# A change to a kernel

A Trainium2 kernel in Tile. Each change is traced through the code before it is run; then its result is given, and at the end why.

## The inputs

From the reference program:

~~~python
D_MODEL = 1024
BATCH = 1
SEQ = 1024
DEPTH = 1
N_META = 16
CHUNK = 128
META_PAD = CHUNK - N_META
RET_HEADS = 4
RET_DK = 128
RET_DV = 256
ATT_HEADS = 8
ATT_GROUPS = 2
ATT_HD = 128
WINDOW = 128
ROPE_THETA = 10000.0
EPS = 1e-6
NEG_INF = -1e30
RET_QK = RET_HEADS * RET_DK
RET_V = RET_HEADS * RET_DV
ATT_Q = ATT_HEADS * ATT_HD
ATT_KV = ATT_GROUPS * ATT_HD
IN_SPLIT = (RET_QK, RET_QK, RET_V, RET_V, ATT_Q, ATT_KV, ATT_KV, ATT_Q, D_MODEL, D_MODEL)
D_IN = 2 * RET_QK + 2 * RET_V + 2 * ATT_Q + 2 * ATT_KV + 2 * D_MODEL
kernel_name = "hybrid_retention_swa_encoder_block"
_drawn_inputs = setup_inputs
def setup_inputs(seed: int = 0) -> dict:
    key = jax.random.key(seed)
    ks = jax.random.split(key, 12)
    f32 = jnp.float32
    nrm = jax.random.normal
    base_decay = jnp.log(2.0 ** (5.0 + jnp.arange(RET_HEADS, dtype=f32)) - 1.0)
    return {
        "x": nrm(ks[0], (BATCH, SEQ, D_MODEL), f32),
        "meta_tokens": nrm(ks[1], (N_META, D_MODEL), f32),
        "pre_norm_w": 1.0 + 0.02 * nrm(ks[2], (DEPTH, D_MODEL), f32),
        "w_in": nrm(ks[3], (DEPTH, D_MODEL, D_IN), f32) * D_MODEL ** -0.5,
        "ret_decay_fwd": base_decay[None] + 0.1 * nrm(ks[4], (DEPTH, RET_HEADS), f32),
        "ret_decay_bwd": base_decay[None] + 0.1 * nrm(ks[5], (DEPTH, RET_HEADS), f32),
        "ret_norm_w": 1.0 + 0.02 * nrm(ks[6], (DEPTH, RET_V), f32),
        "w_ret_branch": nrm(ks[7], (DEPTH, RET_V, D_MODEL), f32) * RET_V ** -0.5,
        "attn_sink": 0.5 * nrm(ks[8], (DEPTH, ATT_HEADS), f32),
        "w_attn_branch": nrm(ks[9], (DEPTH, ATT_Q, D_MODEL), f32) * ATT_Q ** -0.5,
        "w_out": nrm(ks[10], (DEPTH, D_MODEL, D_MODEL), f32) * D_MODEL ** -0.5,
        "post_norm_w": 1.0 + 0.02 * nrm(ks[11], (DEPTH, D_MODEL), f32),
    }
def setup_inputs(seed=0):
    import zlib
    import numpy as np
    out = dict(_drawn_inputs(seed))
    spreads = {}
    factors = {}
    for name, (base, spread) in spreads.items():
        noise = np.random.default_rng([zlib.crc32(name.encode()), seed]).standard_normal(out[name].shape)
        drawn = base * np.exp(spread * noise) if base else spread * noise
        out[name] = __import__('jax').numpy.asarray(drawn.astype(out[name].dtype))
    for name, factor in factors.items():
        out[name] = (out[name] * factor).astype(out[name].dtype)
    return out
~~~

## The kernel

This version passes the check below. Parts that the changes do not touch are left out, as marked.

~~~python
from contextlib import ExitStack
import concourse.bass as bass
import concourse.tile as tile
from concourse import mybir
from concourse._compat import with_exitstack
F32 = mybir.dt.float32
R = mybir.dt.float32r
AF = mybir.ActivationFunctionType
ALU = mybir.AluOpType
D = 1024
SEQ = 1024
NM = 16
T = NM + SEQ
P = 128
KT = D // P
NB = SEQ // P
NH = 4
EPS = 1e-6
SCALE = 128 ** -0.5
PIECES = [(0, 272), (272, 528), (528, 784), (784, 1040)]
HALVES = [(16, 528), (528, 1040)]
MW = 416
LEFT = 48
FILL = (9, 9, 7, 7, 7, 7, 6, 6), (7,) * 8, (7, 6, 6, 6, 6, 6, 6, 5), (5, 5, 5, 5, 5, 5, 8)
PRE = {u: (2, 3) if u > 5 else (2,) for u in range(2, 14)}
U_QK, U_V, U_G = 0, 4, 8
U_AK, U_AV, U_AQ, U_AG = 12, 13, 14, 18
U_GR, U_GA = 22, 26
def cols(c):
    return (0, NM) if c == 0 else (NM + P * (c - 1), NM + P * c)
@with_exitstack
def block_kernel(ctx: ExitStack, tc: tile.TileContext, x0, xT, x, meta, w_in, w_rb, w_ab, w_out, post_w,
                 rope, tab, out):
    nc = tc.nc
    PSUM = bass.MemoryType.PSUM
    keep = ctx.enter_context(tc.tile_pool(name="keep", bufs=1))
    edge = ctx.enter_context(tc.tile_pool(name="edge", bufs=1, side="right"))
    w_stack = ExitStack()
    wp = w_stack.enter_context(tc.tile_pool(name="wp", bufs=1, side="right"))
    ps = ctx.enter_context(tc.tile_pool(name="ps", bufs=1, reuse_waits="tile", space=PSUM))
    dram = ctx.enter_context(tc.tile_pool(name="dram", bufs=1, space=bass.MemoryType.DRAM))
    banks = {"pj": 3, "p1": 2, "p2": 2, "p3": 1}
    def bank(tag, name):
        return ps.tile([P, 512], F32, tag=tag, bufs=banks[tag], name=name)
    pj, p1, p2, p3 = ((lambda name, tag=tag: bank(tag, name)) for tag in banks)
    oTr_d = dram.tile([KT, P, SEQ], F32, tag="oTr", name="oTr_d")
    oTa_d = dram.tile([KT, P, SEQ], F32, tag="oTa", name="oTa_d")
    rows_d = dram.tile([T], F32, tag="rows", name="rows_d")
    mx_d = dram.tile([KT, P, SEQ], F32, tag="mx", name="mx_d")
    tg_d = dram.tile([2 * KT, P, SEQ], F32, tag="tg", name="tg_d")
    e_d = {(u, p): dram.tile([P, 512], F32, tag=f"e{u}{p}", name=f"e{u}_{p}") for u in PRE for p in PRE[u]}
    xs_d = [dram.tile([4, P, 2, 512], F32, tag=f"xs{i}", name=f"xs{i}") for i in range(2)]
    pre_d = {n: [dram.tile([P, 4, 512], F32, tag=f"pre{n}{s}", name=f"pre{n}{s}") for s in range(2)]
             for n in ("T1", "T2", "T3", "T4")}
    latest = []
    def mm3(o, ah, al, bh, bl, first, last, free_group=False):
        kw = {"skip_group_check": True} if free_group else {}
        nc.tensor.matmul(o, ah, bh, start=first, stop=False, **kw)
        nc.tensor.matmul(o, al, bh, start=False, stop=False, **kw)
        latest[:] = [nc.tensor.matmul(o, ah, bl, start=False, stop=last, **kw).ins]
        return latest[0]
    def follow(*ins):
        st = ExitStack()
        for i in ins:
            st.enter_context(tc.issue_after(i))
        return st
    def pool_hi(o, i):
        return nc.gpsimd.tensor_scalar(o, i, 1.0, 1.0, op0=ALU.mult, op1=ALU.mult).ins
    def dve_lo(o, i, hi):
        return nc.vector.tensor_tensor(o, i, hi.bitcast(F32), ALU.subtract).ins
    vec = keep.tile([P, 2 * KT], F32, name="vec")
    nsink = edge.tile([P, 24], F32, name="nsink")[:, 0:4]
    dtab = keep.tile([P, 28], F32, name="dtab")
    rcol = keep.tile([P, 9], F32, name="rcol")
    rbc = keep.tile([P, T], F32, name="rbc")
    rnw = keep.tile([P, KT], F32, name="rnw")
    mhalf = keep.tile([P, 40], F32, name="mhalf")
    nc.vector.memset(mhalf, -0.5)
    def fetch_w(src, u):
        raw = [keep.tile([P, 4, 256], F32, tag="wr", bufs=2, name=f"wr{u}_{s}") for s in range(2)]
        for s, t in enumerate(raw):
            asked[:] = [nc.sync.dma_start(t, src[u, :, 4 * s:4 * s + 4, :]).ins]
        return raw
    asked = []
    def halves_w(u):
        hi, lo = [], []
        def split(t, act):
            h, l = (wp.tile([P, 4, 256], R, tag=f"w{x}", bufs=4, name=f"w{x}{u}_{len(hi)}") for x in "hl")
            if act:
                nc.scalar.copy(h, t)
            else:
                pool_hi(h, t)
            hi.append(h)
            lo.append(l)
            return dve_lo(l, t, h)
        return split, ((lambda k, a, b: hi[k // 4][:, k % 4, a:b]), (lambda k, a, b: lo[k // 4][:, k % 4, a:b]))
    def load_w(src, u, act=False):
        split, w = halves_w(u)
        for t in fetch_w(src, u):
            split(t, act)
        return w
    big = [keep.tile([P, KT, LEFT + T], R, name=f"big{s}") for s in range(2)]
    xh, xl = ([b[:, k, LEFT:LEFT + T] for k in range(KT)] for b in big)
    def proj(w, m0, a, b, name):
        wh, wl = w
        t = pj(name)
        for k in range(KT):
            mm3(t[:, 0:b - a], wh(k, m0, m0 + P), wl(k, m0, m0 + P), xh[k][:, a:b], xl[k][:, a:b],
                k == 0, k == KT - 1, True)
            if k < KT - 1:
                yield
        return t
    xm = wp.tile([P, KT, 32 + NM], R, name="xm")
    nc.vector.memset(xm.bitcast(F32), 0.0)
    def pack_meta():
        for i in range(2):
            for s in range(2):
                t = nc.vector.tensor_copy(xm[:, 4 * i:4 * i + 4, 32 * s:32 * s + NM],
                                          big[s][:, 4 * i:4 * i + 4, LEFT:LEFT + NM].bitcast(F32))
        return t.ins
# ... lines 121 to 137 left out
    ra = ra_stack.enter_context(tc.tile_pool(name="ra", bufs=1, reuse_waits="tile"))
    ident = ra.tile([P, P], F32, name="ident")
    cr = ra.tile([P, T], F32, name="cr")
    sr = ra.tile([P, T], F32, name="sr")
    def rope_late(t, a, b, o, nm):
        n = b - a
        m = ra.tile([P, 512], F32, tag="m", bufs=4, name=f"m_{nm}")
        nc.vector.tensor_tensor(m[:, 0:n], t[:, 0:n], sr[:, a:b], ALU.mult)
        nc.vector.tensor_tensor(o[:, 0:n], t[:, 0:n], cr[:, a:b], ALU.mult)
        for r in (0, 64):
            nc.gpsimd.dma_start(o[64 - r:128 - r, 0:n], m[r:r + 64, 0:n], accum_op=ALU.add)
    def rope_evac(t, a, b, o, nm):
        n = b - a
        m1, m2 = (ra.tile([P, 512], F32, tag="m", bufs=4, name=f"m{i}_{nm}") for i in (1, 2))
        nc.vector.tensor_tensor(m1[:, 0:n], t[:, 0:n], cr[:, a:b], ALU.mult)
        nc.vector.tensor_tensor(m2[64:128, 0:n], t[0:64, 0:n], sr[0:64, a:b], ALU.mult)
        rot = nc.vector.tensor_tensor(m2[0:64, 0:n], t[64:128, 0:n], sr[64:128, a:b], ALU.mult).ins
        nc.gpsimd.tensor_tensor(o[:, 0:n], m1[:, 0:n], m2[:, 0:n], ALU.add)
        return rot
    DT = ra.tile([P, NH, P], F32, name="DT")
    tabt = ra.tile([P, MW], F32, tag="tb", bufs=1, name="tabt")
    warm = ra.tile([P, 1], F32, name="warm")
    lg = ra.tile([P, 8], F32, name="lg")
    sumsq, ms, r2 = (ra.tile([P, 9], F32, name=n) for n in ("sumsq", "ms", "r2"))
    qd = ra.tile([P, 2 * NH, NB], F32, name="qd")
    kdr = ra.tile([P, 2 * NH, 9], F32, name="kdr")
    ra.tile([P, 56], F32, name="space_ra")
    nc.vector.memset(warm, 0.0)
    def exponentials(dect):
        v = nc.vector
        v.memset(ecst, 2.718281828459045)
        v.tensor_scalar(neg, dect, -1.0, None, op0=ALU.mult)
        v.tensor_scalar(lg, dect, 0.0, None, op0=ALU.min)
        return v.tensor_tensor(na, dect, neg, ALU.min).ins
    def decays():
        v = nc.vector
        v.tensor_scalar(e2, e, 2.0, None, op0=ALU.add)
        v.reciprocal(e2, e2)
        v.tensor_tensor(s_, e, e2, ALU.mult)
        v.tensor_tensor(ss, s_, s_, ALU.mult)
        return v.tensor_scalar(acc, ss, 1.0 / 17, None, op0=ALU.mult).ins
    def decay_series(js):
        for j in js:
            t = nc.vector.scalar_tensor_tensor(acc, acc, 1.0 / j, ss, op0=ALU.add, op1=ALU.mult)
        return t.ins
    def decay_exponents(idx):
        v = nc.vector
        v.scalar_tensor_tensor(acc, acc, 1.0, s_, op0=ALU.add, op1=ALU.mult)
        v.scalar_tensor_tensor(lg, acc, -2.0, lg, op0=ALU.mult, op1=ALU.add)
        v.tensor_tensor(ex[:, 0:16].rearrange("p (a b c) -> p a b c", a=2, b=2),
                        lg.rearrange("p (b c) -> p b c", b=2).unsqueeze(1).to_broadcast([P, 2, 2, 4]),
                        idx[:, 0:4].rearrange("p (a b) -> p a b", a=2).unsqueeze(3).to_broadcast([P, 2, 2, 4]), ALU.mult)
        v.tensor_scalar(ex[:, 16:20], lg[:, 0:4], idx[:, 4:5], None, op0=ALU.mult)
        return v.tensor_scalar(ex[:, 20:28], lg, float(P), None, op0=ALU.mult).ins
    def decay_columns():
        nc.gpsimd.tensor_tensor(dtab, ecst, ex, ALU.pow)
    def decay_table(hs):
        for h in hs:
            t = ra.tile([P, P], F32, tag="rw", bufs=3, name=f"dd{h}")
            nc.vector.tensor_scalar(t, tabt[:, 2 * P:3 * P], lg[:, 4 + h:5 + h], None, op0=ALU.mult)
            nc.vector.scalar_tensor_tensor(t, tabt[:, P:2 * P], lg[:, h:h + 1], t, op0=ALU.mult, op1=ALU.add)
            nc.scalar.activation(DT[:, h], t, AF.Exp)
    qk = {}
    def evac_qk0(*pieces):
        if 0 not in qk:
            qk[0] = [], ra.tile([P, 4, 272], F32, tag="kp", bufs=2, name="kr0")
        q, kt = qk[0]
        for i in pieces:
# ... lines 206 to 208 left out
            else:
                o = ra.tile([P, 512], F32, tag="q", bufs=6, name=f"qr0_{i}")
# ... lines 211 to 213 left out
    with tc.tile_pool(name="setup", bufs=1, reuse_waits="tile") as st:
        neg, na, e, e2, s_, ss, acc = (st.tile([P, 8], F32, name=n) for n in (
            "neg", "na", "e", "e2", "s_", "ss", "acc"))
        ecst, ex = (st.tile([P, 32], F32, name=n)[:, 0:28] for n in ("ecst", "ex"))
        head = st.tile([P, 40 + T], F32, name="head")
        dect, idx = head[:, 16:24], head[:, 24:29]
        xr = [head[:, 40:]] + [st.tile([P, T], F32, tag="xr", bufs=KT - 1, name=f"xr{k}") for k in range(1, KT)]
        wt = [], []
        raws = []
        for i in range(2):
            raws.append(keep.tile([P, 4, 256], F32, tag="wr", bufs=2, name=f"wr0_{i}"))
            for j, lst in enumerate(wt):
                lst.append(wp.tile([P, 4, 256], R, tag="wl" if j else "wh", bufs=4, name=f"w0_{i}_{j}"))
        wp.tile([P, 16], F32, name="space_w")
        def w0_part(k0, k1):
            v = tuple(t[k0 // 4][:, k0 % 4:k0 % 4 + k1 - k0] for t in (raws, wt[0], wt[1]))
            nc.sync.dma_start(v[0], w_in[U_QK, :, k0:k1, :])
            if k0 == 4:
                nc.scalar.copy(v[1], v[0])
            else:
                raised[k0] = pool_hi(v[1], v[0])
            return lambda: dve_lo(v[2], v[0], v[1])
        raised = {}
        nc.scalar.dma_start(head[:, 0:568], x0[:, 0:568])
# ... lines 238 to 250 left out
        nc.sync.dma_start(tabt[:, 0:3 * P], tab[:, MW:])
        w0 = tuple((lambda k, a, b, l=l: l[k // 4][:, k % 4, a:b]) for l in wt)
        idle = pj("idle")
        zeros = xm.rearrange("p k e -> p (k e)")
# ... lines 255 to 258 left out
        def qk0_mm(k):
            for m0, a, b, o in outs:
                mm3(o[:, 0:b - a], w0[0](k, m0, m0 + P), w0[1](k, m0, m0 + P), xh[k][:, a:b], xl[k][:, a:b],
                    k == 0, k == KT - 1)
        between = {1: lambda: third(), 2: decays, 3: lambda: fifth(), 4: lambda: decay_series((15, 13, 11, 9)),
                   5: lambda: decay_series((7, 5, 3)), 6: lambda: decay_exponents(idx)}
        done = None
        for k in range(KT):
# ... lines 267 to 296 left out
        for c in range(9):
            a, b = cols(c)
            t = st.tile([P, D if c < 7 else T], F32, tag="xn" if c < 7 else "xr", bufs=7 if c < 7 else KT - 1,
# ... lines 300 to 308 left out
        vmeta0 = ra.tile([P, 272], F32, tag="ak", bufs=2, name="vmeta0")[0:NM, 0:256]
        first = [projT(wv0, 0, "pv0_0", vmeta0), projT(wv0, 1, "pv0_1"), projT(wv0, 2, "pv0_2")]
    ra.tile([P, 32], F32, name="space_q")
# ... lines 312 to 325 left out
    def load_mask():
        mask.append(ra.tile([P, MW], F32, tag="tb", bufs=1, name="mask"))
        nc.sync.dma_start(mask[0], tab[:, 0:MW])
    def row_factors():
        nc.sync.dma_start(rows_d[0:NM].unsqueeze(1), rcol[0:NM, 0:1])
        nc.sync.dma_start(rows_d[NM:T].rearrange("(c p) -> p c", p=P), rcol[:, 1:9])
        nc.sync.dma_start(rbc, rows_d.partition_broadcast(P))
    def turn_factors(a, b):
        for t in (cr, sr):
            nc.vector.tensor_tensor(t[:, a:b], t[:, a:b], rbc[:, a:b], ALU.mult)
    def kd_(i, c, n):
        return kdr[0:n, i, c:c + 1]
    def qdf(h, c):
        return qd[:, h, c - 1:c]
    def qdb(h, c):
        return qd[:, NH + h, c - 1:c]
    def cdf(h):
        return dtab[:, 20 + h:21 + h]
    def cdb(h):
        return dtab[:, 24 + h:25 + h]
    va_stack = ExitStack()
    va = va_stack.enter_context(tc.tile_pool(name="va", bufs=1, reuse_waits="tile"))
    vah = va.tile([P, NB, 256], R, name="vah")
    vm = va.tile([P, 256], R, name="vm")
    vmt = va.tile([NM, 256], F32, name="vmt")
    r_stack = ExitStack()
    rp = r_stack.enter_context(tc.tile_pool(name="rp", bufs=1, reuse_waits="tile"))
    rp.tile([P, 48], F32, name="space_v")
    def space(name, n):
        if name not in spaces:
            spaces.append(name)
            rp.tile([P, n], F32, name=name)
    spaces = []
    def gen_qk(h):
        w = load_w(w_in, U_QK + h)
        q, kt = [], ra.tile([P, 4, 272], F32, tag="kp", bufs=2, name=f"kr{h}")
        qk[h] = (q, kt)
        for i, (a, b) in enumerate(PIECES):
            t = yield from proj(w, P, a, b, f"pk{h}_{i}")
            rope_late(t, a, b, kt[:, i], f"k{h}_{i}")
            yield
        for i, (a, b) in enumerate(HALVES):
            t = yield from proj(w, 0, a, b, f"pq{h}_{i}")
            o = ra.tile([P, 512], F32, tag="q", bufs=6, name=f"qr{h}_{i}")
# ... lines 370 to 373 left out
    def retention(h, fill, begin=lambda: None):
# ... lines 375 to 379 left out
        vmeta = rp.tile([NM, 256], F32, tag="vmeta", bufs=2, name=f"vmeta{h}")
# ... lines 381 to 383 left out
        def qs(ts, c):
            return ts[(c - 1) // 4][:, P * ((c - 1) % 4):P * ((c - 1) % 4) + P]
        def ksl(c):
            if c == 0:
                return kt[:, 0, 0:NM]
            i = (c - 1) // 2
            o = P * ((c - 1) % 2) + (NM if i == 0 else 0)
            return kt[:, i, o:o + P]
        def stage1(c):
            n = NM if c == 0 else P
            pv = first.pop(0) if first else projT(wv, c, f"pv{h}_{c}", vmeta)
            vh = rp.tile([P, 256], R, tag="vh", bufs=4, name=f"vh{h}_{c}")
            vl = rp.tile([P, 256], R, tag="vl", bufs=4, name=f"vl{h}_{c}")
# ... lines 397 to 404 left out
            for d in ("f", "b"):
# ... lines 406 to 410 left out
                a = rp.tile([P, P], R, tag="kh" + d, bufs=2, name=f"kh{d}{h}_{c}")
                b = rp.tile([P, P], R, tag="kl" + d, bufs=2, name=f"kl{d}{h}_{c}")
# ... lines 413 to 417 left out
            if c > 0:
                sd = rp.tile([P, P], F32, tag="sd", bufs=3, name=f"sd{h}_{c}")
                a = rp.tile([P, P], R, tag="sh", bufs=3, name=f"sh{h}_{c}")
                b = rp.tile([P, P], R, tag="sl", bufs=3, name=f"sl{h}_{c}")
# ... lines 422 to 426 left out
        def split_state(sr_, nm):
            space("space_S", 48)
            a = rp.tile([P, 256], R, tag="Sh", bufs=2, name=f"Sh{nm}")
            b = rp.tile([P, 256], R, tag="Sl", bufs=2, name=f"Sl{nm}")
            state["S"] = pool_hi(a, sr_)
            dve_lo(b, sr_, a)
            return a, b
        def stage2(c):
# ... lines 435 to 445 left out
            if "f" in kd:
                a, b = kd["f"]
                mm3(pk[:, 0:256], a[0:n], b[0:n], vh[0:n], vl[0:n], True, True)
                new = rp.tile([P, 256], F32, tag="S", bufs=2, name=f"Sf{h}_{c}")
# ... lines 450 to 462 left out
        kvb = [None] + [rp.tile([P, 256], F32, tag="kvb", bufs=NB - 1, name=f"kvb{h}_{c}") for c in range(1, NB)]
        op = [rp.tile([P, 256], F32, tag="op", bufs=NB, name=f"op{h}_{c}") for c in range(NB)]
        for i in range(2):
            qh.append(rp.tile([P, 512], R, tag="qh", bufs=2, name=f"qh{h}_{i}"))
            ql.append(rp.tile([P, 512], R, tag="ql", bufs=2, name=f"ql{h}_{i}"))
# ... lines 468 to 496 left out
        def finish(c):
# ... lines 498 to 501 left out
            if c % 2 == 0:
                ost[0] = rp.tile([P, 2, 256], F32, tag="ost", bufs=2, name=f"ost{h}_{c}")
# ... lines 504 to 510 left out
        for c in range(NB, 0, -1):
            o = op[c - 1]
            if c > 1:
                nxt = kvb[c - 1]
                if c < NB:
                    nxt = rp.tile([P, 256], F32, tag="S", bufs=2, name=f"Sb{h}_{c}")
# ... lines 517 to 524 left out
            bs = rp.tile([P, 6], F32, tag="bs", bufs=2, name=f"bs{h}_{c}")
            mv = rp.tile([P, 2], F32, tag="mv", bufs=2, name=f"mv{h}_{c}")
            rs = rp.tile([P, 1], F32, tag="rs", bufs=2, name=f"rs{h}_{c}")
            nc.vector.bn_stats(bs, o)
            nc.vector.bn_aggr(mv, bs)
            near = nc.vector.tensor_scalar(rs, mv[:, 1:2], EPS, None, op0=ALU.add).ins
            nc.gpsimd.tensor_tensor(rs, rs, mhalf[:, 0:1], ALU.pow)
            state["n", c] = lambda o=o, mv=mv, rs=rs: nc.vector.tensor_scalar(o, o, mv[:, 0:1], rs, op0=ALU.subtract,
                                                                              op1=ALU.mult)
            if c < NB:
                with tc.issue_after(near):
                    state["n", c + 1]()
            if c < 8:
# ... lines 538 to 545 left out
        state["n", 1]()
        pend.extend([lambda: finish(2), lambda: finish(1)])
    def filler(gens):
        def it():
            for g in gens:
                yield from g
        i = it()
        def fill(n=1):
            for _ in range(n):
                next(i, None)
        def drain():
            for _ in i:
                pass
        return fill, drain
    aq, aqs, wq = {}, {}, {}
    def split_q(hp, e_, i):
        o = aq[hp][e_, i].rearrange("p (t q) -> p t q", q=64)
        if (hp, i) not in aqs:
            aqs[hp, i] = [aw.tile([P, 1024], R, tag=f"aq{t}", bufs=2, name=f"aq{t}{hp}_{i}") for t in "hl"], set()
            if len(aqs) == 1:
                aw.tile([P, 48], F32, name="space_aq")
        h, l = (t.rearrange("p (t e q) -> p t e q", e=2, q=64)[:, :, e_] for t in aqs[hp, i][0])
        nc.scalar.copy(h, o)
        dve_lo(l, o, h)
        aqs[hp, i][1].add(e_)
    def fetch_aq(hp):
        raw = fetch_w(w_in, U_AQ + hp)
        split, wq[hp] = halves_w(U_AQ + hp)
        begun["q", hp] = lambda s: split(raw[s], True)
    def fetch_ak():
        raw = fetch_w(w_in, U_AK)
        split, w_ = halves_w(U_AK)
        wak.append(w_)
        begun["k", 1] = lambda s: split(raw[s], True)
    def half_w(which, i, s):
        begun[which, i](s)
    begun = {}
    def gen_aq(hp, i, es=(0, 1)):
        if not i:
            if hp not in wq:
                wq[hp] = load_w(w_in, U_AQ + hp)
            aq[hp] = {}
        a, b = HALVES[i]
        for e_ in es:
            t = yield from proj(wq[hp], P * e_, a, b, f"paq{hp}_{i}{e_}")
            o = ra.tile([P, 512], F32, tag="q", bufs=6, name=f"aq{hp}_{i}{e_}")
            rope_late(t, a, b, o, f"aq{hp}_{i}{e_}")
            aq[hp][e_, i] = o
            yield
# ... lines 595 to 597 left out
    def keys(g, i):
        if not i:
            kT[g] = [ra.tile([P, 4, 272], R, tag="kp", bufs=2, name=f"kT{s}{g}") for s in "hl"]
        kh, kl = kT[g]
        o = rotated_k.pop((g, i))
        s = NM if i == 0 else 0
        nc.scalar.copy(kh[:, i, 0:256], o[:, s:s + 256])
        dve_lo(kl[:, i, 0:256], o[:, s:s + 256], kh[:, i, 0:256])
        if i == 0:
            for j in range(4):
                nc.scalar.copy(kh[:, j, 256:272], o[:, 0:NM])
                dve_lo(kl[:, j, 256:272], o[:, 0:NM], kh[:, j, 256:272])
    def gen_ak(g, pieces_=range(4)):
        if not wak:
            wak.append(load_w(w_in, U_AK))
        for i in pieces_:
            a, b = PIECES[i]
            t = yield from proj(wak[0], P * g, a, b, f"pak{g}_{i}")
            o = rotated_k[g, i] = ra.tile([P, 272], F32, tag="ak", bufs=2, name=f"akr{g}_{i}")
            rope_late(t, a, b, o, f"ak{g}_{i}")
            if not g and i:
                keys(g, i - 1)
            yield
    def last_keys():
        keys(0, 3)
        return
        yield
    SUMS = ("T1", (0, 0), (0, 1), (0, 0)), ("T3", (0, 1), (1, 1), (0, 1)), ("T2", (1, 1), (1, 1), (0, 0)), (
        "T4", (1, 0), (1, 0), (1, 1))
    def sum_fetch(q):
        k, c = q // 2, slice(256 * (q % 2), 256 * (q % 2) + 256)
        for i in range(2):
            xsum[i] = t = ap.tile([P, 2, 256], F32, tag="xs", bufs=2, name=f"xs{i}{q}")
            nc.sync.dma_start(t, xT[4 * i + k, :, NM:T].rearrange("p (j t) -> p j t", j=2)[:, :, c])
    def sum_row(q, part):
        k, c = q // 2, slice(256 * (q % 2), 256 * (q % 2) + 256)
        if not part:
            for i, t in xsum.items():
                nc.scalar.activation(t, t, AF.Copy, scale=vec[:, 4 * i + k:4 * i + k + 1])
        x = {(i, j): t[:, j] for i, t in xsum.items() for j in range(2)}
        for _, o, a, b in SUMS[2 * part:2 * part + 2]:
            nc.vector.tensor_tensor(x[o], x[a], x[b], ALU.subtract)
        if part:
            for i, t in xsum.items():
                last["xs"] = nc.sync.dma_start(xs_d[i][k][:, :, c], t).ins
    xsum = {}
    def pre_load(k, src):
        w[k] = {}
        for i, j in ((0, 0), (0, 1), (1, 1), (1, 0)):
            w[k][i, j] = t = stage(f"w{i}{j}{k}", 1)
            src(t, 4 * i + k, j)
    def pre_split(k, i, behind):
        n, o, a, b = SUMS[i]
        x = w[k]
        with tc.issue_after(behind):
            nc.vector.tensor_tensor(x[o], x[a], x[b], ALU.subtract)
        h, l = (stage(f"w{n}{k}{e_}", s, R) for s, e_ in enumerate("hl"))
        nc.scalar.copy(h, x[o])
        nc.sync.dma_start(pre_d[n][0][:, k], h.bitcast(F32))
        dve_lo(l, x[o], h)
        nc.sync.dma_start(pre_d[n][1][:, k], l.bitcast(F32))
        if n == "T4":
            del w[k]
    w, near = {}, []
    gates = [U_G + u for u in range(4)] + [U_AG + u for u in range(4)] + [U_GR + u for u in range(8)]
    def pre_fetch(u):
        n = P * len(PRE[u])
        raw = [keep.tile([P, 4, 256], F32, tag="wr", bufs=2, name=f"we{u}_{j}") for j in range(len(PRE[u]))]
        for j, t in enumerate(reversed(raw)):
            nc.sync.dma_start(t[:, :, 0:n], w_in[gates[u], :, 4 - 4 * j:8 - 4 * j, 0:n])
        fetched_w[u] = raw
    def pre_sums(u, only=range(3)):
        raw, n = fetched_w[u], P * len(PRE[u])
        t = raw[-1]
        if n > P:
            v = t[:, :, P:n]
            for i in only:
                a, b, op = ((raw[0][:, :, P:n], v, ALU.add), (v, raw[0][:, :, 0:P], ALU.subtract),
                            (t[:, :, 0:P], v, ALU.subtract))[i]
                nc.vector.tensor_tensor(v, a, b, op)
    def pre_sum(u, i):
        pre_sums(u, (i,))
    def pre_parts(u):
        t, n = fetched_w.pop(u)[-1], P * len(PRE[u])
        h = wp.tile([P, 4, 256], R, tag="wh", bufs=4, name=f"weh{u}")[:, :, 0:n]
        l = wp.tile([P, 4, 256], R, tag="wl", bufs=4, name=f"wel{u}")[:, :, 0:n]
        nc.scalar.copy(h, t[:, :, 0:n])
        dve_lo(l, t[:, :, 0:n], h)
        parts[u] = h, l
    def gen_pre(u):
# ... lines 688 to 693 left out
        for p in PRE[u]:
# ... lines 695 to 701 left out
            o = ra.tile([P, 512], F32, tag="m", bufs=4, name=f"e{u}_{p}")
# ... lines 703 to 705 left out
    def hooked(gens, at):
        n = 0
        for g in gens:
            for _ in g:
                with follow(*marks("exp", "sum", "lo", "hi")):
                    for f, *a in at.get(n, ()):
                        f(*a)
                n += 1
                yield
    def pieces(gen, n):
        for _ in range(n):
            yield next(gen)
    def all_pre():
        for u in PRE:
            yield from gen_pre(u)
    pre, fetched_w, parts = all_pre(), {}, {}
    softmax, last = [], {}
    def marks(*names):
        return [last[m] for m in names if m in last]
# ... lines 725 to 729 left out
    def begin_head(h):
        works = ([gen_qk(h + 1), pieces(pre, (4, 4, 8)[h])] if h < 3 else
                 [gen_ak(0), pieces(pre, 8), last_keys(), gen_aq(0, 0)])
        fill, drain = filler(works)
        drains.append(drain)
        heads.append(retention(h, fill, (lambda: begin_head(h + 1)) if h < 3 else lambda: None))
        next(heads[h])
    with tc.issue_after(normed):
# ... lines 738 to 744 left out
    val = [ra.tile([P, 512], R, tag="q", bufs=6, name=f"val{b}") for b in range(NB // 2)]
    nc.vector.memset(vm.bitcast(F32), 0.0)
    def low_value(b):
        return val[b // 2][:, 256 * (b % 2):256 * (b % 2) + 256]
# ... lines 749 to 777 left out
    B = {n: [big[s][:, 4 * i:4 * i + 4, LEFT + half[j].start:LEFT + half[j].stop] for s in range(2)]
         for n, i, j in (("B11", 0, 0), ("T1", 0, 1), ("B21", 1, 0), ("B22", 1, 1))}
    PROD = {1: ("A11", "B11"), 2: ("A12", "B21"), 3: ("S4", "B22"), 4: ("A22", "T4"), 5: ("S1", "T1"),
# ... lines 781 to 783 left out
    def right(n, s, k):
        if n == "T4" and k == 3:
            return margins[s], lambda t: t.rearrange("p (a c) -> p a c", a=KT)
        return B[n][s][:, k], lambda t: t
    POST = {2: (0, 0), 7: (1, 1), 3: (0, 1), 4: (1, 0)}
    final = "o", 3, 4
    sub, mul, add = ALU.subtract, ALU.mult, ALU.add
    def stage(name, j=0, dt=F32):
        return (yp if j else lp).tile([P, 512], dt, tag=f"sg{int(j)}", bufs=8 if j else 7, name=name)
    def gtile(name):
        return gp.tile([P, 512], F32, tag="g", bufs=6, name=name)
    def split_b(n, k, src):
        (h, as_), (l, _) = (right(n, s, k) for s in range(2))
        nc.scalar.copy(h, as_(src))
        dve_lo(l, as_(src), h)
    class Phase:
        def __init__(self, nm, seq, load, post, fetch=None, apart=(), early=(), pre={}):
            self.nm, self.load, self.post, self.fetch, self.pre = nm, load, post, fetch, pre
            self.seq = [(u, p) for u, p in seq if p not in pre.get(u, ())]
            self.apart, self.early = apart, early
            self.raw, self.s, self.ops, self.u, self.e = {}, {}, {}, {}, {}
            self.cur = None
        def block(self, u, n):
            i, j = int(n[1]) - 1, int(n[2]) - 1
            if (u, j) not in self.raw:
                self.load(self.raw_tile(u, j), u, j)
            return self.raw[u, j][:, :, P * i:P * i + P]
        def raw_tile(self, u, j):
            t = (lp if u % 2 else keep).tile([P, 4, 256], F32, tag="wr", bufs=2, name=f"wr{self.nm}{u}_{j}")
            self.raw[u, j] = t
            return t
        def split(self, u, p, src):
            h, l = (lp.tile([P, 4, P], R, tag=t, bufs=LEAD, name=f"{t}{self.nm}{u}_{p}") for t in ("lh", "ll"))
            nc.scalar.copy(h, src)
            dve_lo(l, src, h)
            self.ops[u, p] = h, l
        def prepare(self, u, p):
# ... lines 821 to 835 left out
            elif p == 7:
                t = lp.tile([P, 4, P], F32, tag="st", bufs=3, name=f"st{self.nm}{u}S3")
                g(t, self.block(u, "A11"), self.block(u, "A21"), sub)
                self.split(u, 7, t)
            elif p == 5:
                t = self.s[u] = lp.tile([P, 4, P], F32, tag="st", bufs=3, name=f"st{self.nm}{u}S")
# ... lines 842 to 851 left out
            elif u in self.early:
                t = lp.tile([P, 4, P], F32, tag="st", bufs=3, name=f"st{self.nm}{u}S4")
# ... lines 854 to 892 left out
        def combine(self, u, p, st):
            def new(tag):
                return (lp if tag == "c1" else yp).tile([P, 512], F32, tag=tag, bufs=2, name=f"{tag}{self.nm}{u}")
            def copy(tag):
                st[tag] = new(tag)
                nc.scalar.copy(st[tag], st["X"][0])
            def plus(o, i, at):
                near[:] = [nc.vector.tensor_tensor(o, i, st[at][0], add).ins]
                return o
            def done(at):
                free.append(st[at][1])
# ... lines 904 to 933 left out
                self.post(u, 0, 1, plus(st["u2"], st["u2"], "V"))
                done("V")
            elif p == 3 and not early:
                self.post(u, 0, 1, plus(new("c5") if apart else st["u2"], st["u2"], "Y"))
                done("Y")
            elif p == 4 and apart:
                self.post(u, 1, 0, plus(st["u2"], st["u2"], "W"))
                done("W")
            elif p == 4:
                self.post(u, 1, 0, st["X"][0], new("c5"))
                done("X")
            if "u3" in st and "Y" in st and "c22" not in st:
                st["c22"] = plus(new("c5") if (self.nm, u) == final[:2] else st["u3"], st["u3"], "Y")
                self.post(u, 1, 1, st["c22"])
                if early or 3 in self.pre.get(u, ()) or (self.nm, u) == final[:2]:
                    done("Y")
    LEAD = 6
    ORDER = (1, 5, 6, 2, 7, 3, 4)
    def sequence(n, first=ORDER):
        if n % 2:
            l, o = sequence(n - 1, first), [(n - 1, p) for p in ORDER]
            return l[:14] + o[:5] + l[14:15] + o[5:] + l[15:]
        return [(u + e_, p) for u in range(0, n, 2) for p in (ORDER if u else first) for e_ in range(2)]
    def get_pre(n):
        for s in range(2):
            m = B[n][s].shape[1]
            nc.sync.dma_start(B[n][s].bitcast(F32), pre_d[n][s][:, 0:m])
            if m < 4:
                d, as_ = right(n, s, m)
                nc.sync.dma_start(d.bitcast(F32), as_(pre_d[n][s][:, m]))
    def get_sum(n):
        for k in range(4):
            t = stage(f"x{n}{k}", n in ("T2", "T3"))
            i, j = next(o for m, o, *_ in SUMS if m == n)
            nc.sync.dma_start(t, xs_d[i][k][:, j])
            split_b(n, k, t)
    def refill(nm, src):
        x = {}
        def load(i, j, ks=range(4)):
            def f():
                for k in ks:
                    x[i, j, k] = t = stage(f"{nm}{i}{j}{k}", j)
                    src(t, 4 * i + k, j)
            return f
        def minus(o, a, b):
            return lambda k: nc.vector.tensor_tensor(x[*o, k], x[*a, k], x[*b, k], sub)
        def split(n, i, j):
            return lambda k: split_b(n, k, x[i, j, k])
        def each(at, n, *fs):
            for k in range(4):
                at.setdefault(n + k if len(fs) > 1 else n + k // 2, []).extend([lambda f=f, k=k: f(k) for f in fs])
        def got(n):
            return lambda: get_pre(n)
        def step(at, n, f):
            for k, j in enumerate(n):
                at.setdefault(j, []).append(lambda k=k: f(k))
        if nm == "a":
            at = {-16: [load(0, 0)], -14: [load(1, 1)]}
            each(at, -13, split("B11", 0, 0))
            at.update({-11: [got("T1")], -10: [load(1, 0)], -9: [got("T2")], -5: [got("T3")], -1: [got("T4")]})
            each(at, -7, split("B21", 1, 0))
            each(at, -3, split("B22", 1, 1))
            return at
        at = {-17: [load(0, 0), load(0, 1)], -13: [load(1, 1)], -9: [load(1, 0, range(3))]}
        def sooner(k):
            with tc.issue_after(near[0]):
                minus((0, 1), (0, 1), (0, 0))(k)
        step(at, (-15, -14, -13, -12), sooner)
        step(at, (-13, -12, -11, -10), split("B11", 0, 0))
        step(at, (-11, -10, -9, -8), split("T1", 0, 1))
        step(at, (-9, -8, -7, -6), minus((0, 1), (1, 1), (0, 1)))
        step(at, (-7, -6, -5, -4), split("T2", 0, 1))
        step(at, (-5, -4, -3, -2), minus((0, 0), (0, 1), (0, 0)))
        step(at, (-3, -2, -1, 3), split("B21", 1, 0))
        step(at, (-1, 0, 1, 3), minus((0, 1), (1, 0), (0, 1)))
        at[0].append(load(1, 0, (3,)))
        step(at, (0, 1, 2, 4), split("T3", 0, 0))
        step(at, (4, 5, 6, 7), split("B22", 1, 1))
        step(at, (7, 8, 9, 10), split("T4", 0, 1))
        return at
    def run(phases):
        jobs = [(ph, u, p) for ph, _ in phases for u, p in ph.seq]
        hooks, i = {}, 0
        for ph, src in phases:
            i += len(ph.seq)
            if src:
                for j, f in refill(ph.nm, src).items():
                    hooks.setdefault(i + j, []).extend(f)
        for u in (0, 1):
            hooks.setdefault(len(jobs) - len(ph_o.seq) - 11 + u, []).insert(0, lambda u=u: ph_o.block(u, "A11"))
        for k in range(4):
            hooks[12 * k + 16] = [lambda k=k: pre_load(k, act_src(w_out))]
            for i in range(4):
                hooks[12 * k + 20 + 2 * i] = [lambda k=k, i=i: pre_split(k, i, near[0])]
        n = 0
        for i, (ph, u, p) in enumerate(jobs):
            while n < min(i + LEAD, len(jobs)):
                q, u_, p_ = jobs[n]
                q.prepare(u_, p_)
                n += 1
            yield
            ph.product(u, p)
            for f in hooks.get(i, ()):
                f()
    def w_loader(src, u0=None):
        def load(t, u, j):
            nc.sync.dma_start(t, src[u0[u] if u0 else u, :, 4 * j:4 * j + 4, :])
        return load
    def act_src(d):
        def src(o, k, j):
            nc.sync.dma_start(o, d[k, :, 512 * j:512 * j + 512])
        return src
    late, fetched = [], {}
    def z_fetch(u, i, j):
        if u < 8:
            d = (oTr_d if u < 4 else oTa_d)[2 * (u % 4) + i, :, 512 * j:512 * j + 512]
            v = gtile(f"v{u}{i}{j}")
            nc.sync.dma_start(v, d)
            fetched[u, i, j] = v, d
    def z_post(u, i, j, o, to=None):
        s = slice(512 * j, 512 * j + 512)
        to = o if to is None else to
        nc.vector.tensor_tensor(to, o, rbc[:, half[j]], mul)
        while late:
            late.pop()()
        if u >= 8:
            nc.scalar.activation(to, to, AF.Tanh, scale=0.5)
            nc.sync.dma_start(tg_d[2 * (u - 8) + i, :, s], to)
            return
        if u in (0, 1):
            z_fetch(u, i, j)
        v, d = fetched.pop((u, i, j))
        nc.scalar.activation(to, to, AF.Silu)
        def gated():
            nc.vector.tensor_tensor(to, to, v, mul)
            nc.sync.dma_start(d, to)
        late.append(gated)
    def kept(br, u, j):
        return br and j and u > 1
    def y_fetch(br):
        def fetch(u, i, j):
            s = slice(512 * j, 512 * j + 512)
            g = gtile(f"tg{br}_{u}{i}{j}")
            nc.sync.dma_start(g, tg_d[KT * br + 2 * u + i, :, s])
            m = None
            if kept(br, u, j):
                m = gtile(f"mr{u}{i}{j}")
                nc.sync.dma_start(m, mx_d[2 * u + i, :, s])
            fetched[br, u, i, j] = g, m
        return fetch
    def y_post(br):
        def post(u, i, j, o, to=None):
            s = slice(512 * j, 512 * j + 512)
            to = o if to is None else to
            g, m = fetched.pop((br, u, i, j))
            nc.vector.scalar_tensor_tensor(to, g, 1.0, o, op0=ALU.add, op1=ALU.mult)
            d = mx_d[2 * u + i, :, s]
            if m is not None:
                for b in range(2):
                    if (b, 1) not in ph_o.raw:
                        ph_o.raw_tile(b, 1)
                    v = slice(256 * b, 256 * b + 256)
                    nc.vector.tensor_tensor(ph_o.raw[b, 1][:, 2 * (u - 2) + i, :], to[:, v], m[:, v], ALU.add)
            elif br:
                nc.gpsimd.dma_start(d, to, accum_op=ALU.add)
            else:
                nc.sync.dma_start(d, to)
        return post
    pw = rbc[:, 0:D]
    rows, xres = {}, {}
    def o_head():
        nc.sync.dma_start(pw, post_w.partition_broadcast(P))
        nc.vector.tensor_scalar(pw, pw, 0.5, None, op0=mul)
    def o_load(t, u, j):
        nc.sync.dma_start(t, mx_d[4 * j:4 * j + 4, :, 256 * (u ^ 2):256 * (u ^ 2) + 256].rearrange("k p t -> p k t"))
    def o_post(u, i, j, o, to=None):
        if not rows:
            o_head()
        r = 2 * (u ^ 2) + i
        s = slice(512 * j, 512 * j + 512)
        if r not in rows:
            rows[r] = (gp.tile([P, 3], F32, tag="ms2", bufs=4, name=f"ms2_{r}"), [], [])
            if u == 3:
                xres[i] = (lp if i else keep).tile([P, 4, 256], F32, tag="wr", bufs=2, name=f"xres{i}")
# ... lines 1118 to 1129 left out
    def square(r, m2, c, o):
        m1 = rows[r][2]
        jk = gtile(f"jk{r}_{c}")
        nc.scalar.activation(jk[:, 0:o.shape[1]], o, AF.Square, accum_out=m2[:, c:c + 1])
        if not m1:
            m1.append(gp.tile([P, 1], F32, tag="ms1", bufs=4, name=f"ms1_{r}"))
            nc.vector.tensor_scalar(m1[0], m2[:, c:c + 1], 0.25 / D, EPS, op0=ALU.mult, op1=ALU.add)
        else:
            nc.vector.scalar_tensor_tensor(m1[0], m2[:, c:c + 1], 0.25 / D, m1[0], op0=ALU.mult, op1=ALU.add)
    def o_out(r):
        m2, parts, (m1,) = rows[r]
        nc.gpsimd.tensor_tensor(m1, m1, mhalf[:, 0:1], ALU.pow)
        for s, to, o in parts:
            if r in (2, 3):
                nc.vector.scalar_tensor_tensor(to, to, m1, o[:, s], op0=ALU.mult, op1=ALU.add)
                nc.sync.dma_start(out[P * r:P * r + P, s], to)
                continue
            nc.vector.scalar_tensor_tensor(to, o, m1, pw[:, s], op0=ALU.mult, op1=ALU.mult)
            nc.gpsimd.dma_start(out[P * r:P * r + P, s], to, accum_op=ALU.add)
    def o_tail(o, a):
        m2, parts, _ = rows[3]
        s = slice(a, a + 256)
        square(3, m2, 2 * (a // 256), o[:, s])
        scaled = nc.vector.tensor_tensor(o[:, s], o[:, s], pw[:, s], mul).ins
        if a:
            with tc.issue_after(scaled):
                for c, t, _ in parts:
                    nc.vector.tensor_tensor(t, t, pw[:, c], mul)
            parts.append((slice(0, 512), o, xres[1]))
            o_out(3)
# ... lines 1160 to 1163 left out
    steps = run([(Phase("z", sequence(16, (1, 3, 2, 5, 6, 7, 4)), w_loader(w_in, gates), z_post, z_fetch,
                        early=(0, 1), pre=PRE),
                  act_src(oTr_d)),
                 (Phase("r", sequence(4), w_loader(w_rb), y_post(0), y_fetch(0)), act_src(oTa_d)),
                 (Phase("a", sequence(4), w_loader(w_ab), y_post(1), y_fetch(1)), act_src(w_out)),
                 (ph_o, None)])
    a_stack = ExitStack()
    aw = w_stack.enter_context(tc.tile_pool(name="aw", bufs=1, reuse_waits="tile", side="right"))
    ap = a_stack.enter_context(tc.tile_pool(name="ap", bufs=1, reuse_waits="tile"))
    ap.tile([P, 48], F32, name="space_p")
    pm = [ap.tile([P, 256], R, name=f"pm{i}") for i in range(2)]
    for t in pm:
        nc.vector.memset(t.bitcast(F32), 0.0)
    late_mask = aw.tile([P, 320], F32, name="late_mask")[:, 0:272]
    nc.vector.memset(late_mask, 0.0)
    nc.vector.tensor_copy(late_mask[:, 192:256], mask[0][:, 272:336])
    weights = [ap.tile([P, 2, 401], F32, name=f"p{i}") for i in range(2)]
# ... lines 1181 to 1183 left out
    def attention():
        oa = [None]
        raw = [aw.tile([P, 337], F32, tag=f"raw{x_}", bufs=1, name=f"raw{x_}") for x_ in range(2)]
        st1, st2 = {}, {}
        def window(n, x_):
            if n == 0:
                return 0, 272, (late_mask if x_ else mask[0][:, 144:416]), [(0, 0), (1, 128)], 256
            start = 272 * ((n - 1) // 2) + 128 * ((n - 1) % 2) + 64 * x_
            wid = (208 if x_ else 272) if n == 7 else 336
            own, moff = (128, 256) if n % 2 else (144, 128)
            blocks = [(n - 1, -64 * x_), (n, own - 64 * x_), (n + 1, 272 - 64 * x_)]
            return start, wid, mask[0][:, 0:wid], blocks[:2 if n == 7 else 3], moff - 64 * x_
        def stage1(hp, n):
# ... lines 1197 to 1199 left out
            nm_ = ap.tile([P, 2], F32, tag="nm", bufs=3, name=f"nm{hp}_{n}")
            den = ap.tile([P, 2], F32, tag="den", bufs=3, name=f"den{hp}_{n}")
# ... lines 1202 to 1206 left out
            for x_ in range(2):
# ... lines 1208 to 1211 left out
                if n == 0 and hp:
                    raw[x_] = aw.tile([P, 337], F32, tag=f"raw{x_}", bufs=1, name=f"raw{hp}_{x_}")
# ... lines 1214 to 1225 left out
            both = ap.tile([P, 2, 2, NM], F32, tag="pm2", bufs=2, name=f"pm2_{hp}_{n}")
            ends = hp == 3 and n > 5
            for x_, (wid, w0, _, _) in enumerate(sides):
                v = pp[:, x_, w0:w0 + wid]
                if ends:
                    softmax.append(nc.scalar.activation(v, v, AF.Copy, scale=den[:, x_:x_ + 1]).ins)
                else:
                    nc.gpsimd.tensor_scalar(v, v, den[:, x_:x_ + 1], 1.0, op0=ALU.mult, op1=ALU.mult)
            for x_, (_, w0, _, moff) in enumerate(sides):
                w_ = pp[:, x_, w0 + moff:w0 + moff + NM].unsqueeze(1).to_broadcast([P, 2, NM])
                if ends:
                    softmax.append(nc.scalar.copy(both[:, x_], w_).ins)
                else:
                    pool_hi(both[:, x_], w_)
            pt = [lambda o, x_=x_, w0=w0: pp[:, x_, w0 + o:w0 + o + P] for x_, (_, w0, _, _) in enumerate(sides)]
            st1[hp, n] = (pt, [b for _, _, b, _ in sides], both.rearrange("p a b c -> p (a b c)"))
        def stage2(hp, n):
# ... lines 1243 to 1253 left out
            ah = ap.tile([P, 512], R, tag="pah", bufs=2, name=f"pah{hp}_{n}")
            al = ap.tile([P, 512], R, tag="pal", bufs=2, name=f"pal{hp}_{n}")
# ... lines 1256 to 1263 left out
            if len(blocks) > 2:
                bh_ = ap.tile([P, 256], R, tag="pbh", bufs=2, name=f"pbh{hp}_{n}")
                bl_ = ap.tile([P, 256], R, tag="pbl", bufs=2, name=f"pbl{hp}_{n}")
# ... lines 1267 to 1274 left out
        def stage3(hp, n):
            g = hp // 2
            bl, m = st2.pop((hp, n))
            po = p3(f"po{hp}_{n}")
            for j, (b, h_, l_) in enumerate(bl):
                mm3(po[:, 0:256], *(t[:, P * g:P * g + P] for t in (vah[:, b], low_value(b))), h_, l_, j == 0, False)
            latest[:] = [nc.tensor.matmul(po[:, 0:256], vm[:, P * g:P * g + P], m, start=False,
                                          stop=True).ins]
            if n % 2 == 0:
                oa[0] = ap.tile([P, 2, 256], F32, tag="oa", bufs=2, name=f"oa{hp}_{n}")
# ... lines 1285 to 1297 left out
        with follow(*latest):
            stage1(0, 0)
        for k, (hp, n) in enumerate(chunks):
            ends = k >= len(chunks) - 2
            if not k:
# ... lines 1303 to 1329 left out
    BEGUN = {0: [(fetch_aq, 1)], 9: [(half_w, 'q', 1, 0)], 10: [(sum_fetch, 0)], 12: [(half_w, 'q', 1, 1)],
# ... lines 1331 to 1351 left out
    def x_to_out(r):
        with tc.issue_after(last["xs"]):
            nc.sync.dma_start(out[P * r:P * r + 2 * P], x[P * r:P * r + 2 * P])
# ... lines 1355 to 1358 left out
    lp = ctx.enter_context(tc.tile_pool(name="lp", bufs=1, reuse_waits="tile", side="right"))
# ... lines 1360 to 1373 left out
    yp, gp, yt = (ctx.enter_context(tc.tile_pool(name=n, bufs=1, reuse_waits="tile")) for n in ("yp", "gp", "yt"))
    for n in ("T2", "T3", "T4"):
        B[n] = [yt.tile([P, 3 if n == "T4" else 4, 512], R, name=f"{n}{s}")[:, :, :] for s in range(2)]
# ... lines 1377 to 1399 left out
def arrange(inputs):
# ... lines 1401 to 1403 left out
    def units(w, order):
        n = w.shape[1]
        w = w.reshape(KT, P, n // P, P)[:, :, order]
        return con(w.reshape(KT, P, n // 256, 256).transpose(2, 1, 0, 3))
# ... lines 1408 to 1415 left out
    small = [i["pre_norm_w"][0].reshape(KT, P).T, i["ret_norm_w"][0].reshape(KT, P).T, np.tile(dec, (P, 1)), idx,
             np.repeat(i["attn_sink"][0].reshape(4, 2).T, P // 2, 0), np.zeros((P, 7), np.float32)]
    nat = list(range(8))
    return {
# ... lines 1420 to 1425 left out
        "w_ab": units(i["w_attn_branch"][0], nat),
        "w_out": con(i["w_out"][0].reshape(KT, P, D)),
        "post_w": con(i["post_norm_w"][0]),
        "rope": rope,
        "tab": tab,
    }
_OUT = ((SEQ, D), "float32")
def kernel(**inputs):
# ... lines 1434 to 1438 left out
    for name, a in arrange(inputs).items():
        arrays[f"in_{name}_dram"] = a
        args.append(nc.dram_tensor(f"in_{name}_dram", a.shape, mybir.dt.from_np(a.dtype), kind="ExternalInput").ap())
    args.append(nc.dram_tensor("out_0_dram", _OUT[0], mybir.dt.from_np(np.dtype(_OUT[1])), kind="ExternalOutput").ap())
# ... lines 1443 to 1447 left out
~~~

## The check

Each version is built for the chip and then run in the instruction-level simulator with its race detector on. The run must end, and the outputs must be finite and agree with the reference within bounds. A version can fail by a data race, a semaphore race, a deadlock, NaN or inf, wrong values, a read of memory that it has not written, or a refusal by the build. The simulator fills memory that was never written with NaN and refuses most reads of bytes that still belong to an earlier tile. Tile gives a tile its slot at its first write; tiles of one tag take their slots in the order in which the code first writes them, while other ready work may be reordered; a deadlock over slots is found when the kernel is built. The race detector takes semaphore waits and drains, with what follows from them, as order. Queue order serves between TensorE's matmuls and transposes, except in the row-tile case below; on another engine it does not order a compute instruction's write after an earlier compute instruction's read, whatever the distance. It also counts as data races, when nothing orders them, two engines on one PSUM bank and 32-partition quadrant, reads included; two matmuls from different row tiles of one tiling mode into one bank and quadrant; and two Pool instructions in which different Q7 cores both read or both write the same 16 partitions, the cores being counted from each operand's start partition. A wait on an engine's compute instruction covers its earlier compute instructions. Most reads of SBUF or PSUM bytes last written under another tensor's name are refused, padding included.

## Change 1, to the kernel above

~~~diff
--- before.py
+++ after.py
@@ -1021,10 +1021,10 @@
                     hooks.setdefault(i + j, []).extend(f)
         for u in (0, 1):
             hooks.setdefault(len(jobs) - len(ph_o.seq) - 11 + u, []).insert(0, lambda u=u: ph_o.block(u, "A11"))
-        for k in range(4):
-            hooks[12 * k + 16] = [lambda k=k: pre_load(k, act_src(w_out))]
+        for k, at in enumerate((16, 27, 46, 58)):
+            hooks[at] = [lambda k=k: pre_load(k, act_src(w_out))]
             for i in range(4):
-                hooks[12 * k + 20 + 2 * i] = [lambda k=k, i=i: pre_split(k, i, near[0])]
+                hooks[at + 4 + 2 * i] = [lambda k=k, i=i: pre_split(k, i, near[0])]
         n = 0
         for i, (ph, u, p) in enumerate(jobs):
             while n < min(i + LEAD, len(jobs)):
~~~

### Trace

1. The diff has one hunk, in `run`.
 - `for k, at in enumerate((16, 27, 46, 58))` replaces `for k in range(4)`. It moves the `pre_load` hooks from jobs 16, 28, 40, 52 to 16, 27, 46, 58.
 - `hooks[at + 4 + 2 * i]` moves the `pre_split` hooks from 20..26, 32..38, 44..50, 56..62 to 20..26, 31..37, 50..56, 62..68.
 - Buffers touched: tag `sg1` in `yp` (8 slots), tag `sg0` in `lp` (7 slots), and DRAM tiles `pre_d`. Shapes, banks and tile sizes stay as they were.

2. The hooks are assigned with `=`, not appended. Could one erase another?
 - In full the keys are 16, 20, 22, 24, 26; 27, 31, 33, 35, 37; 46, 50, 52, 54, 56; 58, 62, 64, 66, 68. All twenty differ.

3. Could a key erase a `refill` hook?
 - `sequence(16, ...)` gives 8 * 7 * 2 = 112 jobs. `PRE` removes one entry for u = 2..5 (4) and two for u = 6..13 (16), so phase z has 92.
 - `refill("z", ...)` starts at offset -17, so its first key is 92 - 17 = 75. The new maximum is 68.
 - Phase r adds 28, so its refill starts at 120 - 17 = 103.
 - Phase a ends at 148, and its refill starts at 148 - 16 = 132.
 - The `ph_o.block` hooks sit at 148 - 11 = 137 and 138, since `len(ph_o.seq)` cancels.
 - Nothing is erased.

4. Is each `w[k]` filled before its splits and dropped only afterwards?
 - `pre_load` sets `w[k] = {}` at 27, the splits read it at 31, 33, 35, 37, and `if n == "T4": del w[k]` runs at 37.
 - For k = 3 these are 58, 62..68. The lambdas bind `k=k, i=i`; `at` is consumed at once as a key.
 - In-place sums keep their order, i = 0..3: T1 overwrites (0,0), T3 overwrites (0,1), T2 reads the new (0,0), T4 reads the new (1,1). No reordering there.

5. Does the closer spacing, load at 27 after the last split at 26, overrun `sg1`?
 - k = 0 writes four loaded tiles, then one `l` tile per split (`stage(..., s, R)` with s = 1), four in all: eight slots.
 - The loads of k = 1 need four of these eight slots, whichever are free; k = 0's loaded tiles are w00, w01, w11, w10.
 - Their last readers are in T2 at 24 (w00, subtracted into w11), T3 at 22 (w01), and T4 at 26 (w11 and w10). Every one precedes hook 27 in the code.
 - The `l` tiles of k = 1 need slots of the same tag; k = 0's `l` tiles are each released by `nc.sync.dma_start(pre_d[n][1][:, k], ...)`, also earlier.
 - No tile is held past the point where its slot is wanted.

6. Could the loads at 27 stall the sync queue in a circle?
 - At the latest, they wait for the vector and scalar work, and the stores, of the splits up to 26. That work waits for `near[0]`, an addition in `combine` at job 26 or earlier, and for slots released by earlier stores.
 - Weight loads emitted after hook 27 may queue behind, but feed later products only. `prepare` runs up to LEAD = 6 jobs ahead, and its fetches for jobs through 26 precede the hook.
 - All waits point backwards in the code, so the stall ends.

7. `sg0` holds each `h`, seven slots. Each is read by `dve_lo` and by the store of `pre_d[n][0]`, both in the same `pre_split`. The refill's `load(0, 0)` at 75 comes after the last split at 68; its four tiles, and `load(0, 1)`'s four in `sg1`, wait on finished uses. This closes too.

8. Is `near[0]` valid at the odd jobs 31, 33, ...?
 - `plus` sets it with `near[:] = [...]`, and the first reader stays at job 20, so it exists. An older instruction from a job without an addition is still earlier in the code, so the edge only adds order on VectorE.
 - `combine` and `product` are partly left out; the verdict does not rest on them.

9. Are the stored halves complete before use?
 - `get_pre("T1")` reads `pre_d` at 148 - 11 = 137; the last store is at 68. T4 is read at 147. The writes are to the same DRAM tiles, so Tile orders the read after them.
 - The DMA page of the Trainium skill states that only the full completion count means that the data landed. Tile emits that wait from the tracked dependency.
 - `w_out` is an input, never written.

10. New operands: none. Engines, dtypes and quadrants are those of the same instructions at other times, and no PSUM operand occurs in `pre_load` or `pre_split`.

11. No fault was met. The riskiest access is the reuse of `sg1` by the load at job 27, closed by T4's split at 26, with `del w[k]`, as the last use. Unseen users of `sg1` leave a small doubt about slots. The forecast is that the check is passed.

Verdict before the run: it passes the check (chance of passing: 91 in 100).

### Result

The version passed the check.

## Why change 1 passed

A near version produced NaN or inf:

~~~text
NonfiniteError: preT40_102 has 65536 nan elements, 33.33333333333333%
~~~

From that version to this one:

~~~diff
--- before.py
+++ after.py
@@ -1022,5 +1022,5 @@
         for u in (0, 1):
             hooks.setdefault(len(jobs) - len(ph_o.seq) - 11 + u, []).insert(0, lambda u=u: ph_o.block(u, "A11"))
-        for k, at in enumerate((16, 26, 46, 58)):
+        for k, at in enumerate((16, 27, 46, 58)):
             hooks[at] = [lambda k=k: pre_load(k, act_src(w_out))]
             for i in range(4):
~~~

The place that could break most easily is the hook table. `hooks[at] = [...]` and `hooks[at + 4 + 2 * i] = [...]` assign, so a repeated key silently discards the earlier callable; this rule comes from the code. A block takes `at`, then `at + 4` to `at + 10`, so the next `at` must not equal a split key. With 16, 27, 46, 58 all twenty keys differ, and the `refill` keys start at 75. The tightest join is the k = 0 T4 split at 26 and the k = 1 load at 27. In the kernel before the change the step of 12 gave 28.

The near version had 26. Its `pre_load` for k = 1 replaced `pre_split(0, 3, ...)`, so `pre_d["T4"][0][:, 0]` was never stored. The message fits exactly: tile `preT40` is T4's high half, and `get_pre` reads `pre_d[n][s][:, 0:m]` with m = 3, since `B["T4"]` has 3 of its 4 blocks there. That is 128 * 3 * 512 = 196608 elements, of which one block, 128 * 512 = 65536, is NaN: one third. The differing line is the one that sets `at`, and 27 restores the lost split.

On a chip. No chip run of this version is shown, and a pass in the simulator leaves that open.

The trace in hindsight. Step 2 decided it: it noticed that the hooks are assigned with `=` and listed twenty distinct keys, and step 3 kept the `refill` keys clear of them. The near run confirms that this was the live risk. Recounted, 92, 120, 148, 75, 132 and 137 hold, as do the last readers in step 5. Step 11 named the `sg1` reuse as the riskiest access; the near run puts the danger in the key clash of step 2. Step 8 leaned on the partly left-out `combine` for `near[0]`, and step 6 on its additions; the pass settles those for the simulator.

To carry over. When hooks are rescheduled in a table filled by plain assignment, list every key of every block and check that none repeats, because a repeat drops the earlier work without an error and its output stays unwritten.
